# A change to a kernel

A Trainium2 kernel in raw Bass for eight cores. Each change is traced through the code before it is run; then its result is given, and at the end why.

## The inputs

From the reference program:

~~~python
D_MODEL = 1024
BATCH = 4
SEQ = 4096
DEPTH = 2
GRID_W = 64
CTX_LEN = 256
POOL_WIDTH = 512
POOL_GROUPS = 4
POOL_GROUP_DIM = POOL_WIDTH // POOL_GROUPS
POOL_WINDOWS = (2, 4, 8, 16)
N_HEADS = 8
N_KV_HEADS = 2
HEAD_DIM = 64
Q_GROUP = N_HEADS // N_KV_HEADS
ATTN_WIDTH = N_HEADS * HEAD_DIM
KV_WIDTH = N_KV_HEADS * HEAD_DIM
MIX_WIDTH = POOL_WIDTH + ATTN_WIDTH
PROJ_WIDTH = POOL_WIDTH + ATTN_WIDTH + 2 * KV_WIDTH
WINDOW = 128
BLOCK = 128
ROPE_BASE = 10000.0
ROPE_AXIS_DIM = HEAD_DIM // 2
D_FF = 2816
N_MOD = 9
EPS = 1e-6
NEG_INF = -1e30
def setup_inputs(seed: int = 0) -> dict:
    key = jax.random.key(seed)
    ks = jax.random.split(key, 24)
    f32 = jnp.float32
    nrm = lambda k, shape, s: jax.random.normal(k, shape, f32) * s
    gain = lambda k, shape: 1.0 + 0.1 * jax.random.normal(k, shape, f32)
    return {
        "x": nrm(ks[0], (BATCH, SEQ, D_MODEL), 1.0),
        "c": nrm(ks[1], (BATCH, D_MODEL), 1.0),
        "ctx": nrm(ks[2], (BATCH, CTX_LEN, D_MODEL), 1.0),
        "c_ctx": nrm(ks[3], (D_MODEL,), 1.0),
        "w_mod": nrm(ks[4], (DEPTH, D_MODEL, N_MOD * D_MODEL), D_MODEL ** -0.5),
        "b_mod": nrm(ks[5], (DEPTH, N_MOD * D_MODEL), 0.02),
        "norm_ffn1": gain(ks[6], (DEPTH, D_MODEL)),
        "w_ffn1_in": nrm(ks[7], (DEPTH, D_MODEL, 2 * D_FF), D_MODEL ** -0.5),
        "w_ffn1_out": nrm(ks[8], (DEPTH, D_FF, D_MODEL), D_FF ** -0.5),
        "norm_mix": gain(ks[9], (DEPTH, D_MODEL)),
        "w_in": nrm(ks[10], (DEPTH, D_MODEL, PROJ_WIDTH), D_MODEL ** -0.5),
        "w_pool": nrm(ks[11], (DEPTH, POOL_GROUPS, POOL_GROUP_DIM, POOL_GROUP_DIM), POOL_GROUP_DIM ** -0.5),
        "pool_scale": gain(ks[12], (DEPTH, POOL_WIDTH)),
        "sink": nrm(ks[13], (DEPTH, N_HEADS), 1.0),
        "w_out": nrm(ks[14], (DEPTH, MIX_WIDTH, D_MODEL), MIX_WIDTH ** -0.5),
        "norm_ffn2": gain(ks[15], (DEPTH, D_MODEL)),
        "w_ffn2_in": nrm(ks[16], (DEPTH, D_MODEL, 2 * D_FF), D_MODEL ** -0.5),
        "w_ffn2_out": nrm(ks[17], (DEPTH, D_FF, D_MODEL), D_FF ** -0.5),
        "norm_final": gain(ks[18], (D_MODEL,)),
    }
~~~

## The kernel

This version passes the check below. Parts that the changes do not touch are left out, as marked.

~~~python
import numpy as np
from contextlib import ExitStack
import concourse.bass as bass
import concourse.mybir as mybir
from concourse.bass_utils import run_bass_kernel_spmd
F32 = mybir.dt.float32
BF16 = mybir.dt.bfloat16
AF = mybir.ActivationFunctionType
ALU = mybir.AluOpType
D = 1024
DFF = 2816
NJ = DFF // 128
# ... lines 13 to 15 left out
NCOL = 2560
CTX = 256
WCOLS = 512 + 128 + 256 + 512
EPS = 1e-6
DEPTH = 2
# ... lines 21 to 31 left out
    def view(self, off, dtype, shape):
        esz = 4 if dtype == F32 else 2
        n = int(np.prod(shape))
        assert off % 4 == 0 and off + n * esz <= self.nbytes, (off, n, esz, self.nbytes)
        ap = self.t[:, off // 4: off // 4 + (n * esz + 3) // 4]
        if dtype != F32:
            ap = ap.bitcast(dtype)
        if len(shape) == 2:
            ap = ap.rearrange("p (a b) -> p a b", a=shape[0])
        elif len(shape) == 3:
            ap = ap.rearrange("p (a b c) -> p a b c", a=shape[0], b=shape[1])
        return ap
def subtiles(n, step=512):
    out, off = [], 0
    while off < n:
        m = min(step, n - off)
        out.append((off, m))
        off += m
    return out
class Step:
    def __init__(self, kind):
        self.kind = kind
class Signal:
    def __init__(self, handle):
        self.sem, self.count = handle, 0
    def tick(self, by=1):
        self.count += by
        return self.sem, self.count
# ... lines 60 to 64 left out
    def lacks(self, ev):
        if ev is None or self.least.get(ev[0].name, 0) >= ev[1]:
            return False
        self.least[ev[0].name] = ev[1]
        return True
def build():
    nc = bass.Bass("TRN2", target_bir_lowering=False)
    es = ExitStack()
    with es:
# ... lines 74 to 83 left out
        win = din("win", [DEPTH, 128, 8, WCOLS])
        wout = din("wout", [DEPTH, 128, 8, D])
        wpoolT = din("wpoolT", [DEPTH, 128, 4, 128])
        pscale = din("pscale", [DEPTH, 128, 4])
# ... lines 88 to 93 left out
        A = Arena(nc, es, 212480, "arena")
        pos = [0]
        def alloc(dtype, shape, dma=False):
            esz = 4 if dtype == F32 else 2
            nb = int(np.prod(shape)) * esz
            al = 512 if dma else 64
            pos[0] = (pos[0] + al - 1) // al * al
            v = A.view(pos[0], dtype, shape)
            pos[0] += (nb + al - 1) // al * al
            return v
        hT = alloc(F32, [8, NCOL], dma=True)
# ... lines 105 to 109 left out
        ones = alloc(BF16, [128])
        sc = alloc(BF16, [8, 2])
        modraw_l = [alloc(F32, [72, 2]) for _ in range(2)]
# ... lines 113 to 119 stand in the diff
        rstd = alloc(F32, [512])
        pos[0] = (pos[0] + 511) // 512 * 512
        PH2 = pos[0]
        nTb = alloc(BF16, [8, 1280], dma=True)
# ... lines 124 to 132 left out
        pos[0] = PH2
        nTt = [alloc(BF16, [8, 256]) for _ in range(2)]
        cst = [alloc(F32, [2, 256]) for _ in range(2)]
        rt = [alloc(F32, [256]) for _ in range(2)]
        band = alloc(BF16, [4, 552])
# ... lines 138 to 159 stand in the diff
        mask_s = alloc(BF16, [2, 128])
        sinkl = alloc(BF16, [192])
        assert pos[0] <= A.nbytes, pos[0]
        ps = [es.enter_context(nc.psum_tensor("ps%d" % i, [128, 512], F32)) for i in range(8)]
        PA, PB, PY, PSS, PM = (0, 1), (2, 3), (4, 5), 6, 7
        SBANKS, PVBANKS, FILL = (0, 1, 2), (3, 4), (5, 6, 7)
        signals = {}
        def signal(name):
            signals[name] = Signal(es.enter_context(nc.semaphore(name)))
            return signals[name]
# ... lines 170 to 174 left out
        wm_in = [signal("wm_in%d" % s) for s in range(NWM)]
        out_sent = [signal("out_sent%d" % k) for k in range(8)]
# ... lines 177 to 183 stand in the diff
        mask_in, sinkl_in, band_in, win_in = [signal(s) for s in ("mask_in", "sinkl_in", "band_in", "win_in")]
        woup_in, wou_in, wpl_in, psc_in = [signal(s) for s in ("woup_in", "wou_in", "wpl_in", "psc_in")]
        esink_set, vones_set, wpl_scaled, fuse_mm, fused = [
# ... lines 187 to 193 stand in the diff
        plan = []
        def step(kind):
            st = Step(kind)
            plan.append(st)
            return st
        turn = {}
        def next_of(name, n):
            turn[name] = turn.get(name, -1) + 1
            return turn[name] % n
        emptied = [None] * 8
        h_final = {}
        def h_when(k, c0, n):
            when = [h_final[k, b] for b in range(c0 // 128, (c0 + n + 127) // 128) if (k, b) in h_final]
            if when:
                return max(when, key=lambda ev: ev[1])
            return (x_in[k].sem, 16) if c0 + n <= 512 else (x1_in.sem, 16) if c0 + n <= 1024 else (x2_in.sem, 16) if c0 + n <= 1280 else (x3_in.sem, 16)
        def run(fs):
            for f in fs:
                f()
# ... lines 213 to 277 left out
        sq_free, tmp_free = [None] * 2, [None] * 2
        norm_at = {"acc": None, "sumb": None, "rstd": None}
        nT_free = {}
        def square_step(k, c0, n, where=0):
            st = step("square")
            st.k, st.c0, st.n, st.where = k, c0, n, where
            st.h = h_when(k, c0, n)
            if k == 0:
                st.slot_free = norm_at["acc"]
                st.squared = squared.tick()
                return None
            st.slot = next_of("sq", 2)
            st.slot_free = sq_free[st.slot]
            st.squared = squared.tick()
            st.sumb_free = norm_at["sumb"] if k == 7 else None
# ... lines 293 to 298 stand in the diff
            st.bank_free = emptied[bank]
            norm_at["sumb"] = st.summed = summed.tick()
# ... lines 301 to 312 stand in the diff
                st.rstd, st.mod = tile["rstd"], scaled_at[k] if (l, i) == (0, 0) else scaled_ready[l, i]
                st.slot = next_of("tmp", 2)
# ... lines 315 to 341 stand in the diff
            added = resid_added.tick(len(st.parts))
            emptied[st.bank] = added
# ... lines 344 to 347 left out
        def seg_tiles(l, i, c0, sn):
            return [norm_tile(l, i, c0 + off, n, ("nT", off), lambda: PSS) for (off, n) in subtiles(sn)]
# ... lines 350 to 356 left out
        def ffn(l, f, i, segs, begin={}, after=(), extra=(), in_extra=(), then=None, skew=2):
# ... lines 358 to 365 left out
            for si, (c0, sn) in enumerate(segs):
                sts = subtiles(sn)
                lastseg = si + 1 == len(segs)
                side = list(in_extra) if lastseg else []
                planned = {}
                def load_ahead():
                    for j in range(NJ):
                        if (l, f, si, j) not in slot_of:
                            if j >= NAB and planned.get(j - NAB, 0) < len(sts):
                                return
                            load_ab_of(l, f, si, j)
                def ffn_in(j, off, n):
# ... lines 378 to 384 stand in the diff
                    st.sa_free, st.g_free = sa_free[st.p], g_free.get(off)
                    emptied[PA[st.p]] = st.silu = silu_done.tick()
# ... lines 387 to 440 left out
        utok_free, utok_at, k_at, v_at, q_at = [None] * 6, {}, {}, {}, {}
# ... lines 442 to 448 left out
        def mix_norm(l, h):
            c0, n = half_cols(h, l)
            return norm_tile(l, 1, c0, n, ("nTt%d" % (h % 2), 0), fill_bank)
# ... lines 452 to 458 stand in the diff
            load_cs(l, 0)
# ... lines 460 to 465 stand in the diff
            st.b, st.cs_free = h % 2, cs_free[h % 2]
            cs_at[h] = cs_in[h % 2].tick(16)
# ... lines 468 to 474 stand in the diff
            emptied[st.bank] = v_at[h] = v_set.tick()
# ... lines 476 to 486 left out
        def proj_u(l, h, tb):
            c0, n = half_cols(h, l)
            st = step("proj_u")
            st.b, st.tb, st.blk = h % 2, tb, c0 // 128 + tb
# ... lines 491 to 497 stand in the diff
            st = step("proj_q")
# ... lines 499 to 504 left out
        def pool(l, h, p, nb):
# ... lines 506 to 510 left out
            else:
                st.srcs = [(j0, 144, 0, 0, 136) if h == 1 else (j0, 0, 8, 0, 136)]
                if h > 1:
                    st.srcs.append((j0 - 1, 0, 136, 0, 8))
# ... lines 515 to 521 stand in the diff
            for s in st.srcs:
                utok_free[s[0] % 6] = st.full
# ... lines 524 to 611 left out
        def mix_out(l, h, d, n, half):
            st = step("mix_out")
            st.l, st.i, st.d, st.n, st.c0, st.b = l, 1, d, n, 256 * h, h % 2
            st.loaded, st.fused = mx["load"].wou, mx["fused"]
            st.bank = fill_bank()
# ... lines 617 to 650 stand in the diff
            def kv(h):
# ... lines 652 to 661 left out
            fuses = [(0.43, lambda g=g: fuse(l, g)) for g in range(4)]
            scales = [(0.0, pool_weights)]
# ... lines 664 to 670 left out
            end = 8 if last else 9
            halves = {}
# ... lines 673 to 696 stand in the diff
            nT_free["nT"] = (nT_free["nTt0"][0], nT_free["nTt1"][0], mx["pool_last"], cs_free[0], cs_free[1], rt_free[0])
            ab_free[:] = [mx["pool_last"]] * NAB
# ... lines 699 to 703 left out
        def final_tile(c0, n):
            tile = {}
            def square(k):
                tile["added"] = square_step(k, c0, n)
# ... lines 708 to 714 left out
                tile["rstd"] = rms_step(n, tile["added"], PSS)
            def scale(k, eng="dve"):
                st = step("final")
                st.k, st.c0, st.n, st.rstd, st.gain, st.eng, st.where = k, c0, n, tile["rstd"], tile["gain", k], eng, 0
# ... lines 719 to 722 left out
            tile["square"] = [lambda k=k: square(k) for k in range(8)]
            tile["rms"] = rms
            tile["scale"] = [lambda k=k: scale(k) for k in range(8)]
            return tile
        def final_last(tiles):
            state = {}
            def on_row(d, c0, n):
                w = tiles.index((c0, n))
                state["added", w] = square_step(d, c0, n, w)
# ... lines 732 to 737 stand in the diff
                for w, (c0, n) in enumerate(tiles):
# ... lines 739 to 745 stand in the diff
        def x_later(tile, after):
            st = step("x_later")
            st.tile, st.after = tile, after
            (x1_in, x2_in, x3_in)[tile].tick(16)
# ... lines 750 to 785 stand in the diff
            e.wait_ge(consts_set.sem, 1)
            e.wait_ge(silu_c.sem, 1)
            for st in plan:
# ... lines 789 to 798 left out
                elif st.kind == "mod_first":
                    if waited.lacks(st.loaded):
                        e.wait_ge(*st.loaded)
                    if waited.lacks(st.bank_free):
                        e.wait_ge(*st.bank_free)
                    for m in range(2):
                        for k in range(8):
# ... lines 806 to 812 stand in the diff
                        e.wait_ge(*st.added)
                    e.matmul(ps[st.bank][:, 0:st.n], ones, (sumb, sumb2)[st.where][:, 0:st.n],
                             start=True, stop=True).then_inc(summed.sem, 1)
# ... lines 816 to 823 stand in the diff
                        mm = e.matmul(ps[PA[st.p]][:, 0:st.n], wab_s[st.slot][:, 0, k, :],
# ... lines 825 to 832 left out
                elif st.kind == "ffn_out":
# ... lines 834 to 837 left out
                    if waited.lacks(st.bank_free):
                        e.wait_ge(*st.bank_free)
# ... lines 840 to 842 left out
                    mm.then_inc(out_full.sem, 1)
# ... lines 844 to 851 stand in the diff
                        for k in range(8):
# ... lines 853 to 869 left out
                elif st.kind == "proj_q":
                    if waited.lacks(st.bank_free):
                        e.wait_ge(*st.bank_free)
# ... lines 873 to 875 left out
                    mm.then_inc(q_full.sem, 1)
# ... lines 877 to 884 stand in the diff
                        g = 2 * st.p + gi
# ... lines 886 to 893 left out
                elif st.kind == "fuse":
                    if waited.lacks(st.loads.woup):
                        e.wait_ge(*st.loads.woup)
                    if waited.lacks(st.scaled):
                        e.wait_ge(*st.scaled)
# ... lines 899 to 905 stand in the diff
                        e.wait_ge(*st.q)
                    if waited.lacks(st.k):
                        e.wait_ge(*st.k)
                    if waited.lacks(st.bank_free):
                        e.wait_ge(*st.bank_free)
# ... lines 911 to 944 left out
        def scalar_program(e):
            waited = Waited()
            e.wait_ge(c_in.sem, 16)
# ... lines 948 to 954 stand in the diff
                    op = e.activation(to[:, 0:st.n], hT[:, st.k, st.c0:st.c0 + st.n],
                                      AF.Square).then_inc(squared.sem, 1)
                    if waited.lacks(st.h):
                        op._wait_ge(*st.h)
                elif st.kind == "rms":
                    r = (rstd, tmp_s[0])[st.where][:, 0:st.n]
                    if waited.lacks(st.rstd_free):
                        e.wait_ge(*st.rstd_free)
                    op = e.activation(r, ps[st.bank][:, 0:st.n], AF.Ln, bias=epsb[:, 0:1],
                                      scale=1.0 / D).then_inc(logged.sem, 1)
                    if waited.lacks(st.summed):
                        op._wait_ge(*st.summed)
# ... lines 967 to 973 stand in the diff
                        if waited.lacks(ev):
                            e.wait_ge(*ev)
                    to, off = {"nT": nTb, "nTt0": nTt[0], "nTt1": nTt[1]}[st.dst[0]], st.dst[1]
                    op = e.activation(to[:, st.k, off + st.off:off + st.off + st.n], tmp_s[st.slot][:, 0:st.n], AF.Identity,
                                      bias=modraw_l[st.l][:, 24 * st.i + st.k, st.s:st.s + 1],
                                      scale=Amod_l[st.l][:, st.i, st.k, st.s:st.s + 1]).then_inc(normed.sem, 1)
# ... lines 980 to 994 left out
                elif st.kind == "proj_v":
                    if waited.lacks(st.vones):
                        e.wait_ge(*st.vones)
# ... lines 998 to 1003 stand in the diff
                    if waited.lacks(st.pt_free):
                        e.wait_ge(*st.pt_free)
                    op = e.activation(PT[st.pt], ps[st.bank][:, :], AF.Exp, scale=0.125).then_inc(exped.sem, 1)
                    if waited.lacks(st.full):
                        op._wait_ge(*st.full)
# ... lines 1009 to 1023 left out
        def vector_program(e):
# ... lines 1025 to 1028 left out
            for st in plan:
# ... lines 1030 to 1058 left out
                elif st.kind == "mod_gate":
                    if waited.lacks(st.added):
                        e.wait_ge(*st.added)
                    e.tensor_scalar(gate_l[st.l][:, st.i], modraw_l[st.l][:, (3 * st.i + 2) * 8:(3 * st.i + 3) * 8, :],
                                    0.5 if st.i != 1 else 1.0, None, ALU.mult).then_inc(mod_set.sem, 1)
                elif st.kind == "scale":
                    if waited.lacks(st.rstd):
                        e.wait_ge(*st.rstd)
                    op = e.tensor_tensor(tmp_s[st.slot][:, 0:st.n], hT[:, st.k, st.a:st.a + st.n],
# ... lines 1068 to 1073 stand in the diff
                    if waited.lacks(st.g_free):
                        e.wait_ge(*st.g_free)
                    op = e.tensor_tensor(gTb[:, st.j, st.off:st.off + st.n], sa_s[st.p][:, 0:st.n], ps[PB[st.p]][:, 0:st.n],
                                         ALU.mult).then_inc(gated.sem, 1)
# ... lines 1078 to 1093 left out
                elif st.kind == "pool_weights":
                    if waited.lacks(st.loads.wpl):
                        e.wait_ge(*st.loads.wpl)
# ... lines 1097 to 1104 stand in the diff
                    for hf in range(2):
                        e.tensor_copy(wou[:, st.g, hf * 512:(hf + 1) * 512], ps[st.banks[hf]][:, :]).then_inc(fused.sem, 1)
                elif st.kind == "proj_k":
# ... lines 1108 to 1113 left out
                    if waited.lacks(st.full):
                        op._wait_ge(*st.full)
                    for (to, fr) in ((0, 64), (64, 0)):
                        e.tensor_tensor(rt[1][to:to + 64, 0:n], ps[st.bank][fr:fr + 64, 0:n], cs[to:to + 64, 1, 0:n],
                                        ALU.mult).then_inc(roped.sem, 1)
                    op = e.tensor_tensor(kT[:, st.g, st.c0:st.c0 + n], rt[0][:, 0:n], rt[1][:, 0:n],
# ... lines 1120 to 1126 stand in the diff
                    if waited.lacks(st.full):
                        op._wait_ge(*st.full)
# ... lines 1129 to 1142 left out
                elif st.kind == "pool":
                    if waited.lacks(st.out_free):
                        e.wait_ge(*st.out_free)
                    op = e.tensor_copy(mixcat[st.h % 2][:, 2 * st.p:2 * st.p + 2, 0:st.n],
                                       ps[st.bank][:, :].rearrange("p (g n) -> p g n", g=2)[:, :, 0:st.n]
# ... lines 1148 to 1161 stand in the diff
                        e.wait_ge(*st.full)
                    if waited.lacks(st.out_free):
# ... lines 1164 to 1177 left out
        def gpsimd_program(e):
            waited = Waited()
            for st in plan:
# ... lines 1181 to 1199 left out
                elif st.kind == "square" and st.k > 0:
                    total = (acc, tmp_s[1])[st.where]
# ... lines 1202 to 1208 left out
                    if waited.lacks(st.squared):
                        op._wait_ge(*st.squared)
                elif st.kind == "mix_enter":
                    if waited.lacks(st.read):
                        e.wait_ge(*st.read)
                    if waited.lacks(st.gated):
# ... lines 1215 to 1229 stand in the diff
                        e.wait_ge(*st.rstd)
                    if waited.lacks(st.gain):
                        e.wait_ge(*st.gain)
                    e.tensor_tensor(hT[:, st.k, st.c0:st.c0 + st.n], hT[:, st.k, st.c0:st.c0 + st.n], r[:, 0:st.n],
                                    ALU.mult).then_inc(fin_pool.sem, 1)
        def sync_program(e):
            waited = Waited()
            e.dma_start(out=cTs, in_=cT).then_inc(c_in.sem, 16)
            for st in plan:
# ... lines 1239 to 1246 left out
                elif st.kind == "x_later":
                    if waited.lacks(st.after):
                        e.wait_ge(*st.after)
                    a, b = ((512, 1024), (1024, 1280), (1280, 2560))[st.tile]
                    e.dma_start(out=hT[:, :, a:b], in_=xT[:, :, a:b]).then_inc((x1_in, x2_in, x3_in)[st.tile].sem, 16)
# ... lines 1252 to 1259 stand in the diff
                    e.dma_start(out=cst[st.b][:, :, 0:st.n], in_=csT[:, :, st.c0:st.c0 + st.n]).then_inc(cs_in[st.b].sem, 16)
# ... lines 1261 to 1302 left out
        wins.append(_kmajor(np.concatenate([u, v, kk, q], axis=1)))
# ... lines 1304 to 1318 left out
def _band(out_pos, src_pos, offs, lo, hi):
    P = np.asarray(out_pos)[None, :]
    Q = np.asarray(src_pos)[:, None]
    offs = np.asarray(offs)
    win = P[None, :, :] + offs[:, None, None]
# ... lines 1324 to 1369 left out
    for core in range(8):
# ... lines 1371 to 1375 left out
    for core in range(8):
# ... lines 1377 to 1381 left out
~~~

## The check

Each version is built for the chip and then run in the instruction-level simulator with its race detector on. The run must end, and the outputs must be finite and agree with the reference within bounds. A version can fail by a data race, a semaphore race, a deadlock, NaN or inf, wrong values, a read of memory that it has not written, or a refusal by the build. The simulator fills memory that was never written with NaN and refuses most reads of bytes that still belong to an earlier tile. The race detector takes semaphore waits and drains, with what follows from them, as order. Queue order serves between TensorE's matmuls and transposes, except in the row-tile case below; on another engine it does not order a compute instruction's write after an earlier compute instruction's read, whatever the distance. It also counts as data races, when nothing orders them, two engines on one PSUM bank and 32-partition quadrant, reads included; two matmuls from different row tiles of one tiling mode into one bank and quadrant; and two Pool instructions in which different Q7 cores both read or both write the same 16 partitions, the cores being counted from each operand's start partition. A wait on an engine's compute instruction covers its earlier compute instructions. Most reads of SBUF or PSUM bytes last written under another tensor's name are refused, padding included.

## Change 1, to the kernel above

~~~diff
--- before.py
+++ after.py
@@ -113,7 +113,9 @@
         Amod_l = [alloc(F32, [3, 8, 2]) for _ in range(2)]
         gate_l = [alloc(F32, [3, 8, 2]) for _ in range(2)]
         epsb = alloc(F32, [2])
+        SQ = pos[0]
         sqf = [alloc(F32, [512]) for _ in range(2)]
+        sqb = [A.view(SQ + 1024 * i, BF16, [512]) for i in range(4)]
         acc = alloc(F32, [512])
         sumb = alloc(BF16, [512])
         tmp_s = [alloc(F32, [512]) for _ in range(2)]
@@ -138,22 +140,19 @@
         assert pos[0] <= PH2 + 20480
         pos[0] = PH2 + 20480
         wou = alloc(BF16, [8, D])
+        KT = pos[0]
         kT = alloc(BF16, [2, NCOL])
         Vx = alloc(BF16, [20, 192])
         utok = [alloc(BF16, [512]) for _ in range(6)]
         qT = [alloc(BF16, [8, 256]) for _ in range(2)]
         NPT = 8
         PT = [alloc(BF16, [512]) for _ in range(NPT)]
-        MIXCAT = pos[0]
         mixcat = [alloc(BF16, [8, 256]) for _ in range(2)]
         rcp = alloc(F32, [512])
         assert pos[0] <= PH2 + 88064
-        wplT_h, wplTs_h, psc_h = [], [], []
-        for h in range(2):
-            pos[0] = MIXCAT + 4096 * h
-            wplT_h.append(alloc(F32, [4, 128]))
-            wplTs_h.append(alloc(BF16, [4, 128]))
-            psc_h.append(alloc(F32, [4]))
+        wplT_s = A.view(KT + 2 * 1536, F32, [4, 128])
+        wplTs_s = A.view(KT + 2 * (NCOL + 1536), BF16, [4, 128])
+        psc_s = A.view(KT + 2 * (NCOL + 2048), F32, [4])
         pos[0] = PH2 + 88064
         w_in = alloc(BF16, [8, WCOLS])
         esink = alloc(BF16, [2, 512])
@@ -177,7 +176,7 @@
         vec_in, c_in, sinkf_in, consts_set, silu_c = [signal(s) for s in ("vec_in", "c_in", "sinkf_in", "consts_set", "silu_c")]
         mod_mm, mod_added, mod_set = signal("mod_mm"), signal("mod_added"), signal("mod_set")
         squared, sq_added, summed, logged, rstd_set = [signal(s) for s in ("squared", "sq_added", "summed", "logged", "rstd_set")]
-        times, normed = signal("times"), signal("normed")
+        times, normed, normed_dve = signal("times"), signal("normed"), signal("normed_dve")
         a_full, b_full, silu_done, gated = signal("a_full"), signal("b_full"), signal("silu_done"), signal("gated")
         out_full, resid_added = signal("out_full"), signal("resid_added")
         gain_times, fin_dve, fin_pool = signal("gain_times"), signal("fin_dve"), signal("fin_pool")
@@ -187,7 +186,7 @@
             signal(s) for s in ("esink_set", "vones_set", "wpl_scaled", "fuse_mm", "fused")]
         cs_in = [signal("cs_in0"), signal("cs_in1")]
         v_full, k_full, u_full, q_full = [signal(s) for s in ("v_full", "k_full", "u_full", "q_full")]
-        v_set, roped, k_set, u_set, q_set = [signal(s) for s in ("v_set", "roped", "k_set", "u_set", "q_set")]
+        v_set, roped, k_set, u_set, u_act, q_set = [signal(s) for s in ("v_set", "roped", "k_set", "u_set", "u_act", "q_set")]
         band_full, pooled = signal("band_full"), signal("pooled")
         score_full, exped, masked, pv_mm, pv_logged, recip_set, att_set = [
             signal(s) for s in ("score_full", "exped", "masked", "pv_mm", "pv_logged", "recip_set", "att_set")]
@@ -293,6 +292,25 @@
             st.sum_set = sq_added.now() if k > 1 else None
             sq_free[st.slot] = norm_at["acc"] = sq_added.tick()
             return norm_at["acc"]
+        sqb_free = [None] * 4
+        def sum_step(k, n, slot, ev):
+            st = step("sum")
+            st.k, st.n, st.slot, st.squared = k, n, slot, ev
+            st.bank_free = emptied[PSS] if k == 0 else None
+            sqb_free[slot] = sq_free[0] = sq_free[1] = summed.tick()
+            return sqb_free[slot]
+        def square_only(k, c0, n):
+            st = step("square_only")
+            st.k, st.c0, st.n, st.h = k, c0, n, h_when(k, c0, n)
+            st.slot = next_of("sqb", 4)
+            st.slot_free = [ev for ev in (sqb_free[st.slot], norm_at["acc"]) if ev]
+            return st.slot, squared.tick()
+        def rms_only(n, full):
+            st = step("rms")
+            st.n, st.added, st.bank, st.where, st.summed = n, None, PSS, 0, full
+            st.rstd_free = norm_at["rstd"]
+            st.logged = emptied[PSS] = logged.tick()
+            return rstd_set.tick()
         def rms_step(n, added, bank, where=0):
             st = step("rms")
             st.n, st.added, st.bank, st.where = n, added, bank, where
@@ -301,12 +319,20 @@
             st.rstd_free = norm_at["rstd"]
             st.logged = emptied[bank] = logged.tick()
             return rstd_set.tick()
-        def norm_tile(l, i, c0, n, dst, bank):
-            tile = {}
+        def norm_tile(l, i, c0, n, dst, bank, on_pe=False, split=False):
+            tile, ready = {}, []
             def square(k):
-                tile["added"] = square_step(k, c0, n)
+                if not on_pe:
+                    tile["added"] = square_step(k, c0, n)
+                    return
+                ready.append((k, n, *square_only(k, c0, n)))
+                while ready and (k >= 3 and len(ready) > 3 or k == 7):
+                    tile["sum"] = sum_step(*ready.pop(0))
             def rms():
-                tile["rstd"] = rms_step(n, tile["added"], bank())
+                if not on_pe:
+                    tile["rstd"] = rms_step(n, tile["added"], bank())
+                    return
+                tile["rstd"] = rms_only(n, tile["sum"])
             def scale(k, a, m, s):
                 st = step("scale")
                 st.l, st.i, st.k, st.a, st.n, st.s, st.off = l, i, k, a, m, s, a - c0
@@ -315,27 +341,32 @@
                 st.slot_free = tmp_free[st.slot]
                 st.times = norm_at["rstd"] = times.tick()
                 st.dst, st.dst_free = dst, nT_free.get(dst[0], ())
-                tmp_free[st.slot] = normed_at[dst] = normed.tick()
+                st.eng = "dve" if split and k % 2 else "act"
+                tmp_free[st.slot] = (normed_dve if st.eng == "dve" else normed).tick()
+                normed_at.setdefault(dst, {})[st.eng] = tmp_free[st.slot]
             tile["square"] = [lambda k=k: square(k) for k in range(8)]
             tile["rms"] = rms
             tile["scale"] = [lambda k=k, a=a, m=m, s=s: scale(k, a, m, s)
                              for k in range(8) for (a, m, s) in colset_ranges(c0, n)]
             return tile
         normed_at = {}
-        def chain(tiles):
-            out = []
+        def chain(tiles, lag=2):
+            return sum(chain_parts(tiles, lag), [])
+        def chain_parts(tiles, lag=2):
+            parts = []
             for t in range(len(tiles) + 1):
-                sq = list(tiles[t]["square"]) if t < len(tiles) else [nothing, nothing]
-                out += sq[:2]
-                rest = sq[2:]
+                out = []
+                sq = list(tiles[t]["square"]) if t < len(tiles) else [nothing] * lag
+                out += sq[:lag] if t else sq
+                rest = sq[lag:] if t else []
                 if t:
                     out.append(tiles[t - 1]["rms"])
                     for f in tiles[t - 1]["scale"]:
                         out.append(f)
                         if rest:
                             out.append(rest.pop(0))
-                out += rest
-            return out
+                parts.append(out + rest)
+            return parts
         def resid(st, c0, n):
             st.parts = colset_ranges(c0, n)
             st.gate = gate_ready[st.l, st.i]
@@ -378,7 +409,7 @@
                     st = step("ffn_in")
                     st.off, st.n, st.j = off, n, j
                     st.slot, st.loaded = slot_of[l, f, si, j]
-                    st.ready = normed_at["nT", off]
+                    st.ready = list(normed_at["nT", off].values())
                     st.p = next_of("p", 2)
                     st.a_free, st.b_free = emptied[PA[st.p]], emptied[PB[st.p]]
                     st.a_full, st.b_full = a_full.tick(), b_full.tick()
@@ -452,7 +483,7 @@
         def mix_enter(l):
             st = step("mix_enter")
             st.l, st.read, st.gated, st.modded = l, b_full.now(), gated.now(), mod_mm.now()
-            st.masks, st.sinkl, st.band, st.win = mask_in.tick(16), sinkl_in.tick(16), band_in.tick(16), win_in.tick(16)
+            st.masks, st.sinkl, st.band = mask_in.tick(16), sinkl_in.tick(16), band_in.tick(16)
             st.esink = esink_set.tick(2)
             nT_free["nTt0"] = nT_free["nTt1"] = (st.read,)
             cs_free[0] = cs_free[1] = st.read
@@ -460,6 +491,14 @@
             load_cs(l, 1)
             mx["enter"] = st
         mx = {}
+        def load_win(l, part):
+            st = step("load_win")
+            st.l, st.part, mx["win"] = l, part, win_in.tick(16)
+        def enter_steps(l):
+            side = [lambda: mix_enter(l)] + chain([mix_norm(l, 0), mix_norm(l, 1)])
+            for part in range(4):
+                side.insert(1 + 8 * part, lambda part=part: load_win(l, part))
+            return side
         def load_cs(l, h):
             st = step("load_cs")
             st.c0, st.n = half_cols(h, l)
@@ -468,7 +507,7 @@
         def proj_v(l, h):
             c0, n = half_cols(h, l)
             st = step("proj_v")
-            st.h, st.b, st.blk, st.nb, st.ready, st.win = h, h % 2, c0 // 128, n // 128, normed_at["nTt%d" % (h % 2), 0], mx["enter"].win
+            st.h, st.b, st.blk, st.nb, st.ready, st.win = h, h % 2, c0 // 128, n // 128, list(normed_at["nTt%d" % (h % 2), 0].values()), mx["win"]
             st.bank = fill_bank()
             st.bank_free, st.vones = emptied[st.bank], mx["load"].vones
             st.full = v_full.tick()
@@ -491,7 +530,8 @@
             st.bank = fill_bank()
             st.bank_free, st.utok_free = emptied[st.bank], utok_free[st.blk % 6]
             st.full = u_full.tick()
-            emptied[st.bank] = utok_at[st.blk] = u_set.tick()
+            st.eng = "act" if h <= 1 else "dve"
+            emptied[st.bank] = utok_at[st.blk] = (u_act if st.eng == "act" else u_set).tick()
             nT_free["nTt%d" % (h % 2)] = (st.full,)
         def proj_q(l, h, c):
             c0, n = half_cols(h, l)
@@ -515,7 +555,7 @@
                 st.srcs.append((j0 + 1, 0, 0, 120, 136))
                 if nb == 2:
                     st.srcs.append((j0 + 2, 0, 0, 248, 8))
-            st.u = max((utok_at[s[0]] for s in st.srcs), key=lambda ev: ev[1])
+            st.u = [utok_at[s[0]] for s in st.srcs]
             st.bank = fill_bank()
             st.bank_free, st.out_free = emptied[st.bank], mixcat_free[h % 2]
             st.full = band_full.tick()
@@ -617,34 +657,38 @@
             st.bank_free, st.att, st.pooled = emptied[st.bank], half["att"], mx["pooled", h]
             st.full = mixcat_free[h % 2] = out_full.tick()
             resid(st, 256 * h, n)
-        def weave(units, fill, side, side_from=0.0):
+        def weave(units, fill, side, side_from=0.0, side_to=0.88, units_to=1.0):
             total = sum(c for c, _ in fill) or 1.0
             done, fi, si = 0.0, 0, 0
             n = max(len(units), 1)
             for ui in range(n):
                 if units:
                     unit(*units[ui])
-                while fi < len(fill) and done + 0.5 * fill[fi][0] <= total * (ui + 1) / n:
+                while fi < len(fill) and done + 0.5 * fill[fi][0] <= total * units_to * (ui + 1) / n:
                     done += fill[fi][0]
                     fill[fi][1]()
                     fi += 1
-                    share = (done / total - side_from) / (1.0 - side_from)
+                    share = (done / total - side_from) / (side_to - side_from)
                     while not units and si < len(side) and si < share * len(side):
                         side[si]()
                         si += 1
-                share = ((ui + 1) / n - side_from) / (1.0 - side_from)
+                share = (units_to * (ui + 1) / n - side_from) / (side_to - side_from)
                 while units and si < len(side) and si < share * len(side):
                     side[si]()
                     si += 1
             for c, f in fill[fi:]:
                 f()
+                done += c
+                share = (done / total - side_from) / (side_to - side_from)
+                while si < len(side) and si < share * len(side):
+                    side[si]()
+                    si += 1
             run(side[si:])
         def mix(l, nxt):
             last = l == DEPTH - 1
             first = 1 if last else 0
             st = step("mix_load")
             st.l, st.out_read = l, out_full.now()
-            st.tb = 1 - first
             st.woup, st.wou = woup_in.tick(16), wou_in.tick(16)
             st.wpl, st.psc, st.vones = wpl_in.tick(16), psc_in.tick(16), vones_set.tick()
             mx["load"] = st
@@ -673,24 +717,29 @@
             for h in range(first, end + 1):
                 halves[h], items = items_of(l, h)
                 units = [(l, it, kb, mask) for (it, kb, mask) in items]
-                side, fill, side_from = [], [], 0.0
+                side, fill, side_from, side_to, units_to = [], [], 0.0, 0.88, 1.0
                 if h < 9:
                     fill += kv(h + 1) + (qs(h + 1) if h + 1 <= end else []) + us(h + 1)
                 if h == end - 1 and not last:
                     fill += pools(h) + outs(h - 1, halves[h - 1]) + pools(h + 1)
                 elif h == end:
                     fill += (pools(h) if last else []) + [(0.0, lambda: mix_leave(l))] + outs(h - 1, halves[h - 1])
-                    side, side_from = nxt(), 0.35 if last else 0.05
+                    side, side_from, side_to, units_to = nxt(), 0.35 if last else 0.05, 1.0, 0.75 if last else 0.6
                 else:
                     if h > first:
                         fill += outs(h - 1, halves[h - 1])
                     fill += pools(h)
-                if h == first:
-                    fill += ([] if last else scales) + fuses
+                if h == first and not last:
+                    fill += scales
+                if h == 1:
+                    at = 4
+                    for f in fuses:
+                        fill.insert(at, f)
+                        at += 2
                 if h + 2 <= 9:
                     load_cs(l, h + 2)
                     side = chain([mix_norm(l, h + 2)])
-                weave(units, fill, side, side_from)
+                weave(units, fill, side, side_from, side_to, units_to)
             run([f for _, f in outs(end, halves[end])])
             wo_free[:] = [out_full.now()] * NWO
         def mix_leave(l):
@@ -732,6 +781,8 @@
                 st = step("gain")
                 st.k, st.c0, st.n, st.squared = d, c0, n, squared.now()
                 state["gain", w, d] = gain_times.tick()
+                if d == 7 and w == 0:
+                    step("warm")
             def finish():
                 for w, (c0, n) in enumerate(tiles):
                     state["rstd", w] = rms_step(n, state["added", w], (PSS, PM)[w], w)
@@ -739,7 +790,7 @@
                     for k in range(8):
                         st = step("final")
                         st.k, st.c0, st.n, st.rstd, st.gain, st.where = k, c0, n, state["rstd", w], state["gain", w, k], w
-                        st.eng = "pool" if k % 3 == 2 else "dve"
+                        st.eng = "dve"
                         st.scaled = (fin_dve if st.eng == "dve" else fin_pool).tick()
                         out_sent[k].tick(16)
             return on_row, finish
@@ -750,36 +801,41 @@
         step("opening")
         for j in range(3):
             load_ab_of(0, 0, 0, j)
-        first, second, third = [norm_tile(0, 0, c0, n, ("nT", c0), lambda: PSS) for (c0, n) in subtiles(1280)]
+        first, second, third = [norm_tile(0, 0, c0, n, ("nT", c0), None, on_pe=True, split=True)
+                                for (c0, n) in subtiles(1280)]
         run(first["square"])
         for c in range(8):
             mod_first(c)
-            if c == 5:
+            if c == 2:
                 x_later(0, wm0_in[c].now())
+                first["rms"]()
+            if c == 6:
                 x_later(1, wm0_in[c].now())
-                first["rms"]()
-            if c >= 5:
-                run(first["scale"][2 * (c - 5 if c < 7 else 2):2 * (c - 4 if c < 7 else 8)])
-        later = chain([second, third])
+            if c >= 2:
+                run(first["scale"][2 * (c - 2 if c < 7 else 5):2 * (c - 1 if c < 7 else 8)])
+        later = chain_parts([second, third])
         mods0 = mod_steps(0, [2, 4, 3, 5, 7, 6, 8])
         run([mod_fetch] * 3)
         mods0.insert(9, lambda: x_later(2, b_full.now()))
         ffn(0, 0, 0, [(0, 1280), (1280, 1280)], extra=mods0,
-            begin={0: later[:10], 2: later[10:25], 5: later[25:]}, skew=3,
-            after=[lambda: mix_enter(0)] + chain([mix_norm(0, 0), mix_norm(0, 1)]))
+            begin={1: later[0], 2: later[1], 5: later[2]}, skew=3,
+            after=enter_steps(0))
         mods1 = [mod_steps(1, [1, 0, 2]), mod_steps(1, [4, 3, 5, 7, 6, 8])]
-        mix(0, lambda: chain(seg_tiles(0, 2, 0, 1280)))
-        ffn(0, 1, 2, [(0, 1280), (1280, 1152)], extra=mods1[0], then=(1, 0),
+        parts = chain_parts(seg_tiles(0, 2, 0, 1280), 5)
+        mix(0, lambda: parts[0] + parts[1])
+        ffn(0, 1, 2, [(0, 1280), (1280, 1152)], extra=mods1[0], then=(1, 0), skew=3,
+            begin={0: parts[2][:12], 1: parts[2][12:], 3: parts[3][:9], 4: parts[3][9:]},
             after=chain(seg_tiles(1, 0, 0, 1280)))
         ffn(1, 0, 0, [(0, 1280), (1280, 1152)], extra=mods1[1],
-            after=[lambda: mix_enter(1)] + chain([mix_norm(1, 0), mix_norm(1, 1)]))
-        mix(1, lambda: chain(seg_tiles(1, 2, 256, 1024)))
+            after=enter_steps(1))
+        parts1 = chain_parts(seg_tiles(1, 2, 256, 1024), 5)
+        mix(1, lambda: parts1[0] + parts1[1])
         on_row, finish = final_last([(1280, 512), (1792, 512)])
         def watch():
             on_out[0] = on_row
         def fin_first():
             return chain([final_tile(256, 512), final_tile(768, 512)])
-        ffn(1, 1, 2, [(256, 1024), (1280, 1024)], in_extra=fin_first() + [watch])
+        ffn(1, 1, 2, [(256, 1024), (1280, 1024)], skew=3, begin={0: parts1[2][:9], 1: parts1[2][9:]}, in_extra=fin_first() + [watch])
         finish()
         def tensor_program(e):
             waited = Waited()
@@ -806,7 +862,14 @@
                             mm = e.matmul(ps[st.bank][:, 2 * m:2 * m + 2], wm0_s[st.c][:, m, k, :],
                                           sc[:, k, :], start=(k == 0), stop=(k == 7))
                     mm.then_inc(mod_mm.sem, 1)
-                elif st.kind == "rms":
+                elif st.kind == "sum":
+                    if waited.lacks(st.bank_free):
+                        e.wait_ge(*st.bank_free)
+                    if waited.lacks(st.squared):
+                        e.wait_ge(*st.squared)
+                    e.matmul(ps[PSS][:, 0:st.n], ones, sqb[st.slot][:, 0:st.n],
+                             start=(st.k == 0), stop=(st.k == 7)).then_inc(summed.sem, 1)
+                elif st.kind == "rms" and st.added:
                     if waited.lacks(st.bank_free):
                         e.wait_ge(*st.bank_free)
                     if waited.lacks(st.added):
@@ -816,8 +879,9 @@
                 elif st.kind == "ffn_in":
                     if waited.lacks(st.loaded):
                         e.wait_ge(*st.loaded)
-                    if waited.lacks(st.ready):
-                        e.wait_ge(*st.ready)
+                    for ev in st.ready:
+                        if waited.lacks(ev):
+                            e.wait_ge(*ev)
                     if waited.lacks(st.a_free):
                         e.wait_ge(*st.a_free)
                     for k in range(8):
@@ -844,8 +908,9 @@
                 elif st.kind == "proj_v":
                     if waited.lacks(st.win):
                         e.wait_ge(*st.win)
-                    if waited.lacks(st.ready):
-                        e.wait_ge(*st.ready)
+                    for ev in st.ready:
+                        if waited.lacks(ev):
+                            e.wait_ge(*ev)
                     if waited.lacks(st.bank_free):
                         e.wait_ge(*st.bank_free)
                     for tb in range(st.nb):
@@ -877,8 +942,9 @@
                 elif st.kind == "pool":
                     if waited.lacks(st.band):
                         e.wait_ge(*st.band)
-                    if waited.lacks(st.u):
-                        e.wait_ge(*st.u)
+                    for ev in st.u:
+                        if waited.lacks(ev):
+                            e.wait_ge(*ev)
                     if waited.lacks(st.bank_free):
                         e.wait_ge(*st.bank_free)
                     for gi in range(2):
@@ -899,7 +965,7 @@
                     for hf in range(2):
                         if waited.lacks(st.free[hf]):
                             e.wait_ge(*st.free[hf])
-                        e.matmul(ps[st.banks[hf]][:, :], wplTs_h[st.loads.tb][:, st.g, :],
+                        e.matmul(ps[st.banks[hf]][:, :], wplTs_s[:, st.g, :],
                                  wou[:, st.g, hf * 512:(hf + 1) * 512], start=True, stop=True).then_inc(fuse_mm.sem, 1)
                 elif st.kind == "score":
                     if waited.lacks(st.q):
@@ -948,7 +1014,17 @@
             e.activation(sc, cTs, AF.Silu).then_inc(silu_c.sem, 1)
             e.wait_ge(consts_set.sem, 2)
             for st in plan:
-                if st.kind == "square":
+                if st.kind == "square_only":
+                    for ev in st.slot_free:
+                        if waited.lacks(ev):
+                            e.wait_ge(*ev)
+                    op = e.activation(sqb[st.slot][:, 0:st.n], hT[:, st.k, st.c0:st.c0 + st.n],
+                                      AF.Square).then_inc(squared.sem, 1)
+                    if waited.lacks(st.h):
+                        op._wait_ge(*st.h)
+                elif st.kind == "warm":
+                    e.activation(epsb[:, 1:2], epsb[:, 0:1], AF.Ln)
+                elif st.kind == "square":
                     if waited.lacks(st.slot_free):
                         e.wait_ge(*st.slot_free)
                     to = (acc, tmp_s[1])[st.where] if st.k == 0 else sqf[st.slot]
@@ -967,7 +1043,7 @@
                     op = e.activation(r, r, AF.Exp, scale=-0.5).then_inc(rstd_set.sem, 1)
                     if waited.lacks(st.logged):
                         op._wait_ge(*st.logged)
-                elif st.kind == "scale":
+                elif st.kind == "scale" and st.eng == "act":
                     if waited.lacks(st.mod):
                         e.wait_ge(*st.mod)
                     for ev in st.dst_free:
@@ -998,6 +1074,12 @@
                     op = e.copy(Vx[:, st.blk:st.blk + st.nb, :].rearrange("p b (x d) -> p b x d", x=3)[:, :, 0::2, :],
                                 ps[st.bank][:, 0:128 * st.nb].rearrange("p (b g d) -> p b g d", b=st.nb, g=2)
                                 ).then_inc(v_set.sem, 1)
+                    if waited.lacks(st.full):
+                        op._wait_ge(*st.full)
+                elif st.kind == "proj_u" and st.eng == "act":
+                    if waited.lacks(st.utok_free):
+                        e.wait_ge(*st.utok_free)
+                    op = e.copy(utok[st.blk % 6], ps[st.bank][:, :]).then_inc(u_act.sem, 1)
                     if waited.lacks(st.full):
                         op._wait_ge(*st.full)
                 elif st.kind == "score":
@@ -1068,6 +1150,19 @@
                                          rstd[:, st.off:st.off + st.n], ALU.mult).then_inc(times.sem, 1)
                     if waited.lacks(st.slot_free):
                         op._wait_ge(*st.slot_free)
+                    if st.eng == "dve":
+                        if waited.lacks(st.mod):
+                            e.wait_ge(*st.mod)
+                        for ev in st.dst_free:
+                            if waited.lacks(ev):
+                                e.wait_ge(*ev)
+                        if waited.lacks(st.times):
+                            e.wait_ge(*st.times)
+                        off = st.dst[1] + st.off
+                        e.tensor_scalar(nTb[:, st.k, off:off + st.n], tmp_s[st.slot][:, 0:st.n],
+                                        Amod_l[st.l][:, st.i, st.k, st.s:st.s + 1],
+                                        modraw_l[st.l][:, 24 * st.i + st.k, st.s:st.s + 1],
+                                        ALU.mult, ALU.add).then_inc(normed_dve.sem, 1)
                 elif st.kind == "ffn_in":
                     if waited.lacks(st.b_full):
                         e.wait_ge(*st.b_full)
@@ -1097,8 +1192,8 @@
                     if waited.lacks(st.loads.psc):
                         e.wait_ge(*st.loads.psc)
                     for g in range(4):
-                        e.tensor_scalar(wplTs_h[st.loads.tb][:, g, :], wplT_h[st.loads.tb][:, g, :],
-                                        psc_h[st.loads.tb][:, g:g + 1], None, ALU.mult).then_inc(wpl_scaled.sem, 1)
+                        e.tensor_scalar(wplTs_s[:, g, :], wplT_s[:, g, :],
+                                        psc_s[:, g:g + 1], None, ALU.mult).then_inc(wpl_scaled.sem, 1)
                 elif st.kind == "fuse":
                     if waited.lacks(st.full):
                         e.wait_ge(*st.full)
@@ -1120,7 +1215,7 @@
                                          ALU.add).then_inc(k_set.sem, 1)
                     if waited.lacks(st.roped):
                         op._wait_ge(*st.roped)
-                elif st.kind == "proj_u":
+                elif st.kind == "proj_u" and st.eng == "dve":
                     if waited.lacks(st.utok_free):
                         e.wait_ge(*st.utok_free)
                     op = e.tensor_copy(utok[st.blk % 6], ps[st.bank][:, :]).then_inc(u_set.sem, 1)
@@ -1148,14 +1243,6 @@
                                        ).then_inc(pooled.sem, 1)
                     if waited.lacks(st.full):
                         op._wait_ge(*st.full)
-                elif st.kind == "cover":
-                    if waited.lacks(st.masks):
-                        e.wait_ge(*st.masks)
-                    p = PT[st.pt].rearrange("p (h q) -> p h q", h=4)
-                    op = e.tensor_tensor(p, p, mask_s[:, st.mask, :].unsqueeze(1).broadcast_to([128, 4, 128]),
-                                         ALU.mult).then_inc(masked.sem, 1)
-                    if waited.lacks(st.exped):
-                        op._wait_ge(*st.exped)
                 elif st.kind == "attend":
                     rows, den = slice(64 * st.g, 64 * st.g + 64), slice(64 - 64 * st.g, 128 - 64 * st.g)
                     if waited.lacks(st.full):
@@ -1215,15 +1302,25 @@
                         e.wait_ge(*st.gated)
                     if waited.lacks(st.modded):
                         e.wait_ge(*st.modded)
-                    e.dma_start(out=w_in, in_=win[st.l]).then_inc(win_in.sem, 16)
                     e.dma_start(out=mask_s, in_=cmask).then_inc(mask_in.sem, 16)
                     e.dma_start(out=sinkl[0:1, :], in_=sinkl_in_).then_inc(sinkl_in.sem, 16)
                     e.dma_start(out=band, in_=bandT).then_inc(band_in.sem, 16)
+                elif st.kind == "load_win":
+                    ks = slice(2 * st.part, 2 * st.part + 2)
+                    e.dma_start(out=w_in[:, ks, :], in_=win[st.l, :, ks, :]).then_inc(win_in.sem, 16)
                 elif st.kind == "mix_load":
                     if waited.lacks(st.out_read):
                         e.wait_ge(*st.out_read)
                     e.dma_start(out=wou[:, 0:4, :], in_=wout[st.l, :, 0:4, :]).then_inc(woup_in.sem, 16)
                     e.dma_start(out=wou[:, 4:8, :], in_=wout[st.l, :, 4:8, :]).then_inc(wou_in.sem, 16)
+                elif st.kind == "cover":
+                    if waited.lacks(st.masks):
+                        e.wait_ge(*st.masks)
+                    p = PT[st.pt].rearrange("p (h q) -> p h q", h=4)
+                    op = e.tensor_tensor(p, p, mask_s[:, st.mask, :].unsqueeze(1).broadcast_to([128, 4, 128]),
+                                         ALU.mult).then_inc(masked.sem, 1)
+                    if waited.lacks(st.exped):
+                        op._wait_ge(*st.exped)
                 elif st.kind == "final" and st.eng == "pool":
                     r = (rstd, tmp_s[0])[st.where]
                     if waited.lacks(st.rstd):
@@ -1252,8 +1349,8 @@
                 elif st.kind == "mix_load":
                     if waited.lacks(st.out_read):
                         e.wait_ge(*st.out_read)
-                    e.dma_start(out=wplT_h[st.tb], in_=wpoolT[st.l]).then_inc(wpl_in.sem, 16)
-                    e.dma_start(out=psc_h[st.tb], in_=pscale[st.l]).then_inc(psc_in.sem, 16)
+                    e.dma_start(out=wplT_s, in_=wpoolT[st.l]).then_inc(wpl_in.sem, 16)
+                    e.dma_start(out=psc_s, in_=pscale[st.l]).then_inc(psc_in.sem, 16)
                 elif st.kind == "load_cs":
                     if waited.lacks(st.cs_free):
                         e.wait_ge(*st.cs_free)
~~~

### Trace

1. Diff in order.
 - Allocation: `sqb`, four bf16 [512] views at `SQ` over `sqf`; `wplT_s`, `wplTs_s`, `psc_s` move from mixcat into kT.
 - Signals `normed_dve`, `u_act`.
 - `sum_step`, `square_only`, `rms_only`: squares summed on TensorE in bank 6 (`PSS`).
 - `norm_tile` gains `on_pe`, `split`; `normed_at` becomes a dict per engine; `chain_parts` with `lag`.
 - `load_win`: w_in in four DMAs on `win_in`.
 - `proj_u` on ScalarE for h <= 1; `st.u` a list.
 - `weave` pacing; fuses move to h == 1.
 - `warm`, final scaling all on VectorE, opening order, `begin`/`skew`.
 - Engine programs: matching branches; `cover` moves from VectorE to GpSimd.

2. `sqb` bytes. `sqf` is two tiles of 2048 B and `sqb` four of 1024 B, the same 4096 B. `alloc` leaves `pos[0]` a multiple of 64, so `SQ` equals the start of `sqf[0]`.

3. Slots of `square_only`. For k=0,1,2 nothing pops. At k=3 `ready` has four entries, so sum 0 is planned and sets `sqb_free[0]`. Square 4 takes slot 0 and waits on it. At k=7 all of `ready` drains: sums 4 to 7. The next tile's k=0 reuses slot 0 after sum 4. A later `square_step` takes `sq_free[...]`, the last `summed` event, before ScalarE overwrites `sqf`. TensorE completes matmuls in order, so that one event covers all four views.

4. Can bank 6 be disturbed between sum 0 and the Ln? Sum 0 waits `emptied[PSS]`, has `start=(st.k == 0)`, and the rest accumulate. In part 1 of `chain_parts` the third tile plans squares 0 and 1, then the second tile's `rms`, and its sum 0 only at its k=3; by then `emptied[PSS]` is that Ln's `logged`. The Trainium skill's PSUM page says a second group's first matmul in the same bank would clear the first group's bits, so another user of bank 6 inside the span would hurt. The printed ffn banks are PA, PB and PY, 0 to 5. The bank picked by `mod_first` is on omitted lines, so that point stays open.

5. `rms_only` has `added` None; TensorE's `elif st.kind == "rms" and st.added` skips it, while ScalarE waits `st.summed` = sum 7's event. `rstd_free` and `logged` are set as in `rms_step`.

6. Opening order. First-tile columns 0 to 511 give 16 scales. Slices: c=2 gives 0:2, c=3 2:4, c=4 4:6, c=5 6:8, c=6 8:10, c=7 10:16; all sixteen, with k never above c. `scaled_at[k]` is filled on an omitted line; eight `mod_first` steps of two column chunks suit one k per c.

7. Split scaling. Odd k: VectorE writes `tmp_s`, waits its own `st.times`, then `tensor_scalar` with fp32 [128,1] scalars, mult then add, matching `func(scale*in+bias)` of the ScalarE form. The explicit wait answers the warning that VectorE's pipeline drain does not secure a same-engine read after write. `tmp_free` carries whichever semaphore belongs to the reader. `ffn_in` waits every value of `normed_at["nT", off]`. Stale "dve" entries in later ffns are old counts and harmless.

8. `begin` at rounds 1, 2, 5 with skew 3. Part 0 is eight squares, part 1 finishes the second tile, part 2 the third. The old list cut at 10 and 25, which finished the same tiles at rounds 2 and 5. For ffn(0,1,2), parts 2 and 3 finish by rounds 1 and 4; skew 3 over three tiles is already used by the first ffn.

9. `lag=5`: tile t+1's squares 0 to 4 precede tile t's `rms`. Its k=0 overwrites `acc` after `norm_at["acc"]`, the k=7 add. Its own k=7 writes `sumb` after that `rms`, through `sumb_free`. Five is below eight, so the single `sumb` holds.

10. kT overlay. wplT_s: KT+3072 to 5120, group 0 columns 1536 to 2559. wplTs_s: 8192 to 9216, group 1 columns 1536 to 2047. psc_s: 9216 to 9232. kT columns from 1536 come with half 6, planned in trip h=5; fuses are in trip 1. Could `proj_k` overwrite before a fuse reads? It waits `k_full` from a later TensorE instruction, and the fuse had waited `scaled`, which follows both DMA waits. The incoming DMA waits `out_read`: earlier TensorE reads of gTb and kT precede it, and those had waited for the writers.

11. Does `mix_out` of half 0 see the fuse? In layer 0, trip 1's fill is kv(2), qs(2), us(2), outs(0), pools(1). Fuses land at 4, 6, 8, 10, after seven original entries. With v, two k, four q and two u, outs start at entry nine. Scales run in trip 0, or on omitted lines for the last layer, as the old conditional already had.

12. `load_win`. Inserted at 1, 9, 17, 25, all after `mix_enter`, whose GpSimd waits precede these DMAs on the issuing queue. `mx["win"]` is 64, then 128. The DMA page warns that intermediate counts on a shared semaphore prove nothing; `proj_v` waits the full total, so all four have landed.

13. `proj_u` on ScalarE waits `utok_free` and `u_full`; bank release is `u_act`. `pool` waits each source's own event, which a `max` over two semaphores would not do.

14. `cover` on GpSimd: SBUF operands only, all 128 partitions from 0. It waits `masks` and `exped`, then increments `masked`, whose only visible producer moves whole. Reloading `mask_s` follows `b_full`, behind the PV matmuls that use the masked tiles. VectorE loses only the waits on masks and `exped`; `attend` waits `st.full`.

15. `weave` at h == end. Scales on nTb must be planned after `mix_leave`. Layer 0: `mix_leave` heads the fill at cost 0, so it runs in the first trip. Layer 1: the first scale is entry 14 of 25, needing (x-0.35)/0.65 > 0.56, x about 0.71; the outs following `mix_leave` are about half the matmul work, so it is planned by then. The old chain reached its first scale at x about 0.55.

16. `warm` writes only `epsb[:, 1:2]`; biases read column 0. All `final` steps tick `fin_dve`, consistent with `st.eng`.

17. No fault follows from printed lines. The riskiest access is `wplTs_s` inside kT, closed by `k_full` behind the fuse matmuls; after it comes the long accumulation in bank 6, with `mod_first`'s bank unseen. Expected: the version passes.

Verdict before the run: it passes the check (chance of passing: 77 in 100).

### Result

The version passed the check. It also gave the right result on a Trainium2 chip.

## Why change 1 passed

A near version failed with a data race:

~~~text
RaceCondition: Single-core race (core 0)
WRITE(arena) without proper synchronization with prior op READ(arena) which is PE instruction #190, but this WRITE is only synchronized with PE instructions through #181.
Prior Instruction I-269 :  PE Matmult out=[dt.float32@ps6_set:[[512, 128], [1, 512]]] in=[dt.bfloat16@arena_set+43200:[[106240, 128], [1, 512]], dt.bfloat16@arena_set+41536:[[106240, 128], [1, 128]]] start_tensor_calc=False stop_tensor_calc=False tile_size=(128, 128) tile_position=(0, 0)  update:S[summed]++1
[cut]
~~~

From that version to this one:

~~~diff
--- before.py
+++ after.py
@@ -327,12 +327,10 @@
                     return
                 ready.append((k, n, *square_only(k, c0, n)))
-                if k >= 3:
-                    sum_step(*ready.pop(0))
+                while ready and (k >= 3 and len(ready) > 3 or k == 7):
+                    tile["sum"] = sum_step(*ready.pop(0))
             def rms():
                 if not on_pe:
                     tile["rstd"] = rms_step(n, tile["added"], bank())
                     return
-                while ready:
-                    tile["sum"] = sum_step(*ready.pop(0))
                 tile["rstd"] = rms_only(n, tile["sum"])
             def scale(k, a, m, s):
~~~

The easiest place to break is reuse of an `sqb` slot across tiles. `square_only` takes its wait from `sqb_free[st.slot]` when the plan is made, and that entry names only sums already planned. `chain_parts` with lag 2 plans the third tile's squares 0 and 1 before the second tile's `rms`. Here the condition `or k == 7` drains `ready` first, so sums 4 to 7 are recorded and square 1 waits for sum 5, the last reader of slot 1.

The near version popped one sum per square from k=3, that is sums 0 to 4, and left 5, 6 and 7 to `rms`. The third tile's square 1 then found sum 1's event in `sqb_free[1]`.

The printed allocations from `ones` (41536) put `SQ` at 42688, counted in bf16 elements. The message's 43200 is SQ+512, slot 1, read by a matmul into `ps6` that increments `summed`. The writer is cut off. The printed plan leaves one candidate: each tile's square 5 waits for that tile's sum 1, and the first tile's `rms` plans its sum 5 before any second-tile square. So it is that third-tile square, covered only through PE #181, against sum 5 of the 512-wide second tile, #190.

The rule, a write needs a wait that covers the last read on another engine, is shown by the message; that the wait is fixed at planning time comes from the code.

The trace in hindsight. The forecast was right. Step 3 decided it: the drain at k=7 plans sums 4 to 7 before the next tile takes a slot. Step 4 noticed that squares 0 and 1 precede the second tile's `rms`, though it used this for bank 6 only. Step 17 ranked `wplTs_s` riskier than the `sqb` slots; the near run shows the slots were the tight place.

Step 4 (`mod_first`'s bank), step 6 (`scaled_at` and sixteen scales), step 10 (column origin of half 6), step 11 (unit counts) and step 15 (the share of the outs, with `kv(9)` and `us(9)` also ahead of `mix_leave` unmentioned) rested on left-out lines or a guess. The simulator pass settles these for this schedule there; the chip's right result is separate evidence.

To carry over. When a plan records a slot's last reader as it goes, check that every read of the slot is planned before the next write to that slot takes its wait, above all where a pipelined order starts the next tile before the previous tile's closing step.
